# A change to a kernel

A Trainium2 kernel in raw Bass. Each change is traced through the code before it is run; then its result is given, and at the end why.

## The inputs

From the reference program:

~~~python
D_MODEL = 1024
BATCH = 1
SEQ = 512
DEPTH = 1
D_MIX = D_MODEL
ATTN_WIDTH = D_MIX // 2
SSM_WIDTH = D_MIX - ATTN_WIDTH
QK_NOPE_DIM = 128
QK_ROPE_DIM = 64
V_HEAD_DIM = 128
N_ATTN_HEADS = ATTN_WIDTH // V_HEAD_DIM
Q_RANK = D_MODEL // 4
KV_RANK = D_MODEL // 8
ROPE_THETA = 10000.0
Q_BLOCK = 128
SSM_GROUP_CH = 16
SSM_GROUPS = SSM_WIDTH // SSM_GROUP_CH
SSM_STATE = 64
DT_MIN = 1e-3
DT_MAX = 1e-1
EPS = 1e-6
SPLITS = (Q_RANK, KV_RANK, QK_ROPE_DIM, ATTN_WIDTH, SSM_WIDTH, SSM_WIDTH)
D_IN = sum(SPLITS)
DEPTH_2 = 2
HEAD_DIM = 64
N_NSA_HEADS = 8
N_NSA_KV = 2
NSA_GROUP = N_NSA_HEADS // N_NSA_KV
N_FOX_HEADS = 8
MIX_WIDTH = (N_NSA_HEADS + N_FOX_HEADS) * HEAD_DIM
N_BRANCH = 3
CMP_LEN = 32
CMP_STRIDE = 16
CMP_HIDDEN = 256
SEL_BLOCK = 64
SEL_TOPK = 16
WINDOW = 512
SEL_Q_BLOCK = 32
ROPE_THETA_2 = 500000.0
ROPE_DIMS = HEAD_DIM // 4
D_FF = 4 * D_MODEL
NORM_EPS = 1e-6
NEG_INF = -1e30
FORCED_SCORE = 1e4
NSA_Q_COLS = N_NSA_HEADS * HEAD_DIM
def setup_inputs(seed=0):
    out = dict(first_inputs(seed))
    for name, value in second_inputs(seed + 1).items():
        if name != "x":
            out[name + "_2"] = value
    return out
def setup_inputs(seed=0):
    import zlib
    import numpy as np
    out = dict(_drawn_inputs(seed))
    spreads = {}
    factors = {'s5_lam_re': 200.0,
     'b_glu': 8.0,
     'b_nsa_gate_2': 36.326,
     'cmp_pos_k_2': 8.0,
     'cmp_b1_k_2': 64.0,
     'cmp_b2_k_2': 200.0,
     'cmp_b1_v_2': 8.0,
     'cmp_b2_v_2': 6.528,
     's5_lam_im': 24.896,
     's5_log_dt': 26.168,
     's5_b_re': 34.376,
     's5_b_im': 34.432,
     's5_c_re': 34.008,
     's5_c_im': 34.472}
    for name, (base, spread) in spreads.items():
        noise = np.random.default_rng([zlib.crc32(name.encode()), seed]).standard_normal(out[name].shape)
        drawn = base * np.exp(spread * noise) if base else spread * noise
        out[name] = __import__('jax').numpy.asarray(drawn.astype(out[name].dtype))
    for name, factor in factors.items():
        out[name] = (out[name] * factor).astype(out[name].dtype)
    return out
~~~

## The kernel

This version passes the check below. Parts that the changes do not touch are left out, as marked.

~~~python
from contextlib import ExitStack
from collections import namedtuple
import numpy as np
import concourse.bass as bass
from concourse import mybir
F32 = mybir.dt.float32
F32R = mybir.dt.float32r
I32 = mybir.dt.int32
ALU = mybir.AluOpType
ACT = mybir.ActivationFunctionType
AX_X = mybir.AxisListType.X
P = 128
SEQ = 512
D = 1024
T = SEQ // P
KD = D // P
EPS = 1e-6
Q_RANK, KV_RANK, ROPE1 = 256, 128, 64
H1, NOPE, VD = 4, 128, 128
WIDE = 512
G, CH, ST = 32, 16, 64
L = 8
NC = SEQ // L
NQ, GQ = 4, 8
# ... lines 25 to 68 left out
    half = HD // 4 // 2
# ... lines 70 to 76 left out
def swap_matrix(block, half, sign=1.0):
# ... lines 78 to 111 left out
ONE_SEMS = (
    "par_in par_ps par dt_e par_exp "
    "u_ps u_sb uT_ps uT gs_ps gs za_ps za_sq za_rstd zn znT_ps znT ga_ps ga "
    "bglu_in angle trig rope_done "
    "bc_in cT_ps cT b_bar m1 m1T_ps w1T m3 tap_ps tap_sb taps toep st_ps turn_sb tables turned state y_ps yp "
    "ge geT_ps geT glu_ps glu_x glu_s glu_y mixer_sq mixer_rstd ssm_o "
    "latent_ps score_hi rq score_lo v1 "
    "a_s_ps a_min a_exp a_pT_ps a_pT a_o_ps a_o at_o "
    "m1ix_ps mix1_act m1ix wo_lo").split()
# ... lines 121 to 127 left out
DQ = 2 * GQ
NK = L + 1
def one_units(a, unit, colblock, quad, t_blocks, sem):
# ... lines 131 to 133 left out
    quad("gs", [((0, 512), t_blocks(w, (c_gs, c_gs + 512)))], sem.gs_ps, T)
    quad("za", [((0, 448), t_blocks(w, (c_q, 448)))], sem.za_ps, T)
    quad("ga", [((0, 512), t_blocks(w, (c_ga, c_ga + 512)))], sem.ga_ps, T)
# ... lines 137 to 144 left out
    for half in range(2):
        quad(f"wo{half}", [((0, 512), t_blocks(a["w_out"][0], (512 * half, 512 * half + 512)))], sem.out_ps, 6 + 2 * half)
def build(nc, a, out, first=True, second=True):
# ... lines 148 to 160 left out
    with ExitStack() as ctx:
        sem = namedtuple("Semaphores", names)(*[ctx.enter_context(nc.semaphore("s_" + n)) for n in names])
# ... lines 163 to 172 left out
        WR = sb("WR", NS, 1024)
# ... lines 174 to 182 left out
        neghalf = sb("neghalf", T)
# ... lines 184 to 247 left out
        R_PRE1, R_QN, R_KVN, R_AO, R_SO = 0, 8, 10, 11, 15
# ... lines 249 to 459 left out
        def norm_rstd(pool, v, t):
# ... lines 461 to 463 left out
            pool_link(nc.gpsimd.tensor_scalar(ms[:, t:t + 1], ss[:, t:t + 1], 1.0 / D, EPS, ALU.mult, ALU.add))
            nc.gpsimd.tensor_tensor(rstd[:, t:t + 1], ms[:, t:t + 1], neghalf[:, 0:1], ALU.pow).then_inc(sem.rstd, 1)
# ... lines 466 to 483 left out
        def norm_evacuate_one(engine, queue, t, half):
            i = 2 * t + half
            queue.wait_ge(sem.xT, i + 1)
            for k in range(4):
                src = ps[norm_bank(0, t, half)][:, P * k:P * k + P].rearrange("p (c i) -> p i c", i=L)
                dst = HT[:, 4 * half + k, :].rearrange("p (i c) -> p i c", i=L)[:, :, t * (P // L):(t + 1) * (P // L)]
# ... lines 490 to 537 left out
        def post_factor(pool, w, t):
            pool.wait_ge(sem.post_sq, 8 * w + order_of(w).index((t, 1)) + 1)
            if w:
                pool.wait_ge(sem.x_new, T * (w - 1) + t + 1)
            pool_link(nc.gpsimd.tensor_tensor(pms[:, t:t + 1], pss[:, t, 0:1], pss[:, t, 1:2], ALU.add))
            pool_link(nc.gpsimd.tensor_scalar(pms[:, t:t + 1], pms[:, t:t + 1], 1.0 / D, EPS, ALU.mult, ALU.add))
            nc.gpsimd.tensor_tensor(prstd[:, t:t + 1], pms[:, t:t + 1], neghalf[:, 0:1], ALU.pow)\
# ... lines 545 to 552 left out
        def post_add(dve, w, t):
            dve.wait_ge(sem.post_rstd, T * w + t + 1)
            dve.wait_ge(sem.post_y, 8 * w + order_of(w).index((t, 1)) + 1)
# ... lines 556 to 622 left out
        def dve_link(ins, eng=nc.vector):
            chains["dve"] += 1
            ins.then_inc(sem.dve_chain, 1)
            eng.wait_ge(sem.dve_chain, chains["dve"])
        def pool_link(ins, eng=nc.gpsimd):
            chains["pool"] += 1
            ins.then_inc(sem.pool_chain, 1)
            eng.wait_ge(sem.pool_chain, chains["pool"])
# ... lines 631 to 634 left out
        if first:
            GA, GS = carve(0, T, WIDE), carve(2048, T, WIDE)
            ZT = carve(4096, 4, SEQ)
            YP = carve(6144, T, WIDE)
# ... lines 639 to 643 left out
            M1 = carve(15616, DQ, L * CH)
# ... lines 645 to 647 left out
            CC, SS_ = carve(19840, DQ, NC), carve(20864, DQ, NC)
# ... lines 649 to 665 left out
            TN = nc.alloc_sbuf_tensor_at("TN", [P, DQ * NC], F32, offset=at_ff)[:].rearrange("p (g c) -> p g c", g=DQ)
            DEC = [BIG[:, 8192:8704], nc.alloc_sbuf_tensor_at("DEC1", [P, GQ * NC], F32, offset=at_ff + 4 * 1024)[:]]
            C8, S8 = (v.rearrange("p (g n) -> p g n", n=L) for v in (cos2, sin2))
# ... lines 669 to 674 left out
            QR, V1 = carve(12288, 2, SEQ), carve(13312, T, WIDE)
            COS1, SIN1 = BIG[:, 15360:15872], BIG[:, 15872:16384]
            O1 = carve(16384, T, WIDE)
            PR1, PT1 = carve(18432, 2, SEQ), carve(19456, 2, SEQ)
            YG, GT_ = carve(20480, T, WIDE), carve(22528, 4, SEQ)
            GTMP, BGLU = carve(24576, 2, WIDE), BIG[:, 25600:26112]
# ... lines 681 to 692 left out
            ass, ams, ars = sb("ass", 2, T), sb("ams", T), sb("ars", 2, T)
# ... lines 694 to 718 left out
        def one_pe(pe):
# ... lines 720 to 733 left out
            def gs(m, k_from=0, k_to=KD):
                if k_from == 0:
                    pe.wait_ge(*((sem.dt_e, 2), (sem.hT, 8), (sem.uT, 4), (sem.uT, 4))[m])
                natural("gs", BANK_GS[m], m, 512, sem.gs_ps, k_from, k_to)
            def za(m, k_from=0, k_to=KD):
                if k_from == 0:
                    pe.wait_ge(sem.gs, m + 1)
                natural("za", BANK_ZA[m], m, 448, sem.za_ps, k_from, k_to)
            def zT(m):
                pe.wait_ge(sem.zn, m + 1)
                for k in range(4):
                    last = nc.tensor.transpose(ps[BANK_ZA[m]][:, P * k:P * k + P], ZN[:, m % 2, P * k:P * k + P], ident[:])
                last.then_inc(sem.znT_ps, 1)
            def ga(m, k_from=0, k_to=KD):
                if k_from == 0:
                    pe.wait_ge(*((sem.znT, 1), (sem.znT, 2), (sem.znT, 3), (sem.ga, 1))[m])
                natural("ga", BANK_GA[m], m, 512, sem.ga_ps, k_from, k_to)
            for m in range(T):
                natural("u", m, m, 512, sem.u_ps)
            s5_pe_c(pe, 0)
            turn_rows(pe)
            pe.wait_ge(sem.u_sb, T)
            for b in range(4):
                for g in range(8):
                    last = nc.tensor.transpose(ps[b][:, NC * g:NC * g + NC], U8[:, 8 * b + g, :], ident[0:NC, 0:NC])
                last.then_inc(sem.uT_ps, 1)
            gs(0, 0, 2)
            pe.wait_ge(sem.uT, 4)
            s5_pe_front(pe, 0, 0)
            gs(0, 2, 4)
# ... lines 764 to 813 stand in the diff
            attention_pe(pe)
            mix_pe(pe)
        def s5_pe_c(pe, q):
            pe.wait_ge(sem.bc_in, N_BC * (q + 1))
            if q:
                pe.wait_ge(sem.tap_sb, q)
            for j in range(4):
                last = nc.tensor.transpose(ps[4][:, P * j:P * j + P], CN[:, j, :], ident[:])
            last.then_inc(sem.cT_ps, 1)
        def s5_pe_front(pe, q, d):
            pe.wait_ge(sem.m1, 2 * q + d + 1)
            if q:
                pe.wait_ge(sem.turned, 4 * q)
            for b in (2 * d, 2 * d + 1):
# ... lines 828 to 840 left out
        def s5_pe_taps(pe, q):
            pe.wait_ge(sem.m3, 2 * q + 2)
            pe.wait_ge(sem.cT, q + 1)
            pe.wait_ge(sem.b_bar, q + 1)
            for b in range(2):
                for part in range(3):
                    for j in range(4):
                        g = 4 * b + j
                        rows = slice(32 * j, 32 * j + CH)
                        lo, hi = ps[4][rows, 240 * b:240 * b + P], ps[4][rows, 240 * b + P:240 * b + 240]
                        if part == 0:
                            last = nc.tensor.matmul(lo, BB[:, GQ + g, :], M3[:, GQ + g, CH:NK * CH], start=True, stop=True)
                        elif part == 1:
                            last = nc.tensor.matmul(lo[:, P - CH:P], BB[:, g, :], M3[:, g, 0:CH], start=False, stop=True,
                                                    skip_group_check=True)
                        else:
                            last = nc.tensor.matmul(hi, BB[:, g, :], M3[:, g, CH:L * CH], start=True, stop=True)
            last.then_inc(sem.tap_ps, 1)
        def s5_pe_outputs(pe, q):
            pe.wait_ge(sem.toep, 128 * (q + 1))
            pe.wait_ge(sem.turned, 4 * (q + 1))
            if q:
                pe.wait_ge(sem.yp, q)
            for j in range(GQ // 2):
                for part in range(3):
                    for i in range(2):
# ... lines 867 to 873 left out
                        else:
                            last = nc.tensor.matmul(y, SV[:, GQ + g, 1:NC + 1], M3[:, GQ + g, 0:L * CH], start=False, stop=True,
# ... lines 876 to 894 left out
        def latent_pe(pe):
            wq = arrived(pe, "uq")
            pe.wait_ge(sem.turned, 4 * NQ)
            pe.wait_ge(sem.znT, T)
            for h in range(H1):
                if h == 2:
                    pe.wait_ge(sem.ga, 3)
# ... lines 902 to 911 left out
                last.then_inc(sem.latent_ps, 1)
            wk = arrived(pe, "ukv")
            for h in range(H1):
                pe.wait_ge(sem.score_lo, h + 1)
                nc.tensor.matmul(ps[h][:], wk[:, 256 * h:256 * h + P], ZT[:, 2, :], start=True, stop=True).then_inc(sem.latent_ps, 1)
            for r in range(3):
                if r == 0:
                    pe.wait_ge(sem.ga, T)
                else:
                    pe.wait_ge(sem.rq, r)
                nc.tensor.matmul(ps[ROPE_BANK[r]][:], swap1[:], KRT if r == 0 else QR[:, r - 1, :], start=True, stop=True)\
                    .then_inc(sem.latent_ps, 1)
            wvv = wk.rearrange("p (h c) -> p h c", h=H1)[:, :, NOPE:NOPE + VD]
            for m in range(T):
# ... lines 926 to 932 stand in the diff
            pe.wait_ge(sem.v1, T)
            pe.wait_ge(sem.score_lo, 2 * H1 + 1 + H1)
            for u in range(NU1 + 4):
                if u < NU1:
                    h, m = u // T, u % T
                    if u >= 3:
                        pe.wait_ge(sem.a_exp, u - 2)
                    tok = slice(P * m, P * m + P)
                    product(ps[u % 3][:], [QN_R[:, h, tok], QN_LO[:, h, tok]], [KN_R[:, h, :], KN_LO[h]], True, False)
                    o = 64 * (h % 2)
                    nc.tensor.matmul(ps[u % 3][:], QS[:, h, tok], KR_HL[:, 0, :], start=False, stop=False)
                    nc.tensor.matmul(ps[u % 3][:], QS[o:o + 64, h, tok], KR_HL[o:o + 64, 1, :], start=False, stop=True)\
                        .then_inc(sem.a_s_ps, 1)
# ... lines 946 to 955 left out
                if u in SSM_TURN:
                    m = SSM_TURN.index(u)
                    pe.wait_ge(sem.ssm_o, m + 1)
                    if m:
                        pe.wait_ge(sem.m1ix, m)
                    for k in range(4):
                        last = nc.tensor.transpose(ps[7][:, P * k:P * k + P], YG[:, m, P * k:P * k + P], ident[:])
                    last.then_inc(sem.m1ix_ps, 1)
                w = u - 3
                if 0 <= w < NU1:
                    h, m = w // T, w % T
                    pe.wait_ge(sem.a_pT, w + 1)
                    if m == 0 and h >= 2:
                        pe.wait_ge(sem.a_o, h - 1)
                    for b in range(T):
# ... lines 971 to 977 stand in the diff
            return WO_HI[i][:], WR_R[:, u.slot + pair, :], WR[:, u.slot + pair, :], u
        def wo_hi(act, i):
            hi, lo, whole, u = wo_parts(i)
            act.wait_ge(wring[u.slot], u.landed)
            nc.scalar.activation(hi, whole, ACT.Copy).then_inc(sem.mix1_act, 1)
        def wo_lo(pool, i):
            hi, lo, whole, u = wo_parts(i)
            pool.wait_ge(sem.mix1_act, WO_HI_COUNT[i])
            nc.gpsimd.tensor_tensor(lo, whole, hi.bitcast(F32), ALU.subtract).then_inc(sem.wo_lo, 1)
        def mix1_parts(v, m, k0):
            return v[:, k0:k0 + 4, :].rearrange("p k (c i) -> p k i c", i=L)[:, :, 2 * m:2 * m + 2, :]
        def mix1_hi(act, i, bank, row, k0):
            act.wait_ge(sem.m1ix_ps, i + 1)
            dst = mix1_parts(HT_R, i % T, k0)
            for k in range(4):
                last = nc.scalar.activation(dst[:, k, :, :], ps[bank][:, P * k:P * k + P].rearrange("p (i c) -> p i c", i=2), ACT.Copy,
                                            scale=cols[:, row + k:row + k + 1])
            last.then_inc(sem.mix1_act, 1)
        def mix_pe(pe):
            def half_product(e, k0):
                t, half = MIX_ORDER[e]
                for k in range(k0, k0 + 4):
                    i = WO_ORDER.index((half, k // 2))
                    pe.wait_ge(sem.wo_lo, i + 1)
# ... lines 1002 to 1009 left out
            for m in range(T):
                pe.wait_ge(sem.at_o, m + 1)
# ... lines 1012 to 1025 left out
        TT2 = nc.vector.tensor_tensor
# ... lines 1027 to 1055 left out
        def one_params(dve):
# ... lines 1057 to 1081 left out
            while n < L:
# ... lines 1083 to 1094 left out
        def one_phases(dve):
            _, UC, US, EA = one_params_names()
            nc.vector.tensor_copy(DECAY, EA[:, L, :])
            step = lambda s: [(W_LOW, W_HIGH)[s // 3][:, 256 * (s % 3) + P * i:256 * (s % 3) + P * i + P] for i in range(2)]
            c, w = step(0)
            nc.vector.tensor_copy(c.rearrange("p (a g) -> p a g", a=2), UC[:, L, None, :].to_broadcast([P, 2, DG]))
            nc.vector.tensor_copy(w[:, 0:DG], US[:, L, :])
            dve_link(TS(w[:, DG:], US[:, L, :], -1.0, None, ALU.mult))
# ... lines 1103 to 1109 left out
            both = cs2[:].rearrange("p (a n) -> p a n", n=L)
# ... lines 1111 to 1147 left out
        def s5_weights(dve, q):
            if q:
                dve.wait_ge(sem.m1T_ps, 4 * q)
            for d in range(2):
                s5_inputs(q, d).then_inc(sem.m1, 1)
                dve.wait_ge(sem.m1, 2 * q + d + 1)
        def s5_inputs(q, d):
            step = slice(L - 1, None, -1) if d == 0 else slice(0, L)
# ... lines 1156 to 1158 left out
            ar, ai = (by_group(v, q, d)[:, :, step][:, :, :, None].to_broadcast([P, GQ, L, CH]) for v in (AR, AI))
            bb, bw = (v[:, b_, None, :].to_broadcast([P, GQ, L, CH]) for v in (BB, BW))
# ... lines 1161 to 1164 left out
        def s5_taps_basis(dve, q):
            dve.wait_ge(sem.uT_ps, 4)
            if q:
                dve.wait_ge(sem.y_ps, q)
            dve.wait_ge(sem.cT, q + 1)
            for d in range(2):
                s5_powers(q, d).then_inc(sem.m3, 1)
                dve.wait_ge(sem.m3, 2 * q + d + 1)
# ... lines 1173 to 1180 left out
            TT2(m, ar, c1, ALU.mult)
            dve_link(TT2(t, ai, c2, ALU.mult))
            return TT2(M3[:, b_, :].rearrange("p g n -> p (g n)"), M3[:, b_, :].rearrange("p g n -> p (g n)"),
                       TMP[:, 0:GQ * NK * CH], ALU.add)
        def s5_scans(dve, q):
            flat = lambda v: v.rearrange("p g c -> p (g c)")
            both = lambda d: slice(GQ * d, GQ * d + GQ)
            dve.wait_ge(sem.tables, 2 * q + 2)
            dve.wait_ge(sem.turn_sb, 4 * q + 2)
            TT2(flat(SA), flat(CC), psum[:, 0:2, :].rearrange("p a n -> p (a n)"), ALU.mult)
            dve_link(TT2(flat(TN), flat(TN), flat(SS_), ALU.mult))
            TT2(flat(TN), flat(SA), flat(TN), ALU.add).then_inc(sem.turned, 2)
            dve.wait_ge(sem.turned, 4 * q + 2)
            for d in range(2):
# ... lines 1195 to 1213 stand in the diff
            for t in range(T):
                norm_evacuate_one(nc.vector, dve, t, 0)
                if t + 2 < T:
                    norm_scale(dve, 0, t + 2)
            one_rates(dve)
            one_params(dve)
            one_phases(dve)
            s5_b_bar(dve, 0)
            s5_weights(dve, 0)
# ... lines 1223 to 1231 stand in the diff
                    s5_b_bar(dve, q + 1)
# ... lines 1233 to 1240 stand in the diff
            dve_link(TS(ang, ANG[:, 1, :], col[:, 0:1], None, ALU.mult))
            reduce_angle(ang, ROT[:, 0, :], ROT[:, 1, :]).then_inc(sem.angle, 1)
            for h in range(H1):
                dve.wait_ge(sem.score_hi, h + 1)
                nc.vector.scalar_tensor_tensor(QN_LO[:, h, :], ps[h][:], -SCALE1, QN_R[:, h, :].bitcast(F32), ALU.mult, ALU.subtract)\
                    .then_inc(sem.score_lo, 1)
            dve.wait_ge(sem.trig, NK + 4)
            TS(SIN1, SIN1, col[:, 1:2], None, ALU.mult).then_inc(sem.angle, 1)
            dve.wait_ge(sem.angle, 2)
            for h in range(H1):
                dve.wait_ge(sem.score_hi, H1 + h + 1)
                TT2(KN_LO[h], ps[h][:], KN_R[:, h, :].bitcast(F32), ALU.subtract).then_inc(sem.score_lo, 1)
            def rope_lo(r):
                if r == 0:
# ... lines 1255 to 1285 left out
            for u in range(NU1 + 4):
                if u < NU1:
                    dve.wait_ge(sem.a_s_ps, u + 1)
                    if u >= 4:
                        dve.wait_ge(sem.a_exp, u - 3)
                    nc.vector.tensor_reduce(mn[:, u % 4:u % 4 + 1], ps[u % 3][:], AX_X, ALU.min).then_inc(sem.a_min, 1)
                z = u - 2
                if 0 <= z < NU1:
                    dve.wait_ge(sem.a_pT_ps, z + 1)
                    if z >= 2:
                        dve.wait_ge(sem.a_o_ps, z - 1)
                    nc.vector.tensor_copy(PT1[:, z % 2, :], ps[3 + z % 2][:]).then_inc(sem.a_pT, 1)
                if 4 <= u < 4 + T:
                    m = u - 4
# ... lines 1300 to 1307 stand in the diff
                    dve.wait_ge(sem.a_exp, z + 1)
                    r = rg[:, h % 3, 0:4]
                    dve_link(nc.vector.reciprocal(r, rs[:, 4 * h:4 * h + 4]))
                    dve.wait_ge(sem.a_o_ps, z + 1)
                    for m in range(T):
                        last = TS(O1[:, m, P * h:P * h + P], ps[5 + h % 2][:, P * m:P * m + P], r[:, m:m + 1], None, ALU.mult)
# ... lines 1314 to 1320 stand in the diff
                mix1_copy(dve, 4 + m, AT_BANK[m], R_AO, 0)
            mix_to_norm_dve(dve, 0, HL_IN, lambda i: split_lo(dve, 0, i))
        def mix1_copy(dve, i, bank, row, k0):
            dve.wait_ge(sem.at_o if k0 == 0 else sem.ssm_o, T)
            dve.wait_ge(sem.mix1_act, MIX1_HI_COUNT[i])
            hi, lo = mix1_parts(HT_R, i % T, k0), mix1_parts(MIX1_LO, i % T, k0)
            for k in range(4):
                last = nc.vector.scalar_tensor_tensor(lo[:, k, :, :], ps[bank][:, P * k:P * k + P].rearrange("p (i c) -> p i c", i=2),
                                                      cols[:, row + k:row + k + 1], hi[:, k, :, :].bitcast(F32), ALU.mult, ALU.subtract)
            last.then_inc(sem.m1ix, 1)
        def glu_gate(dve, m):
            dve.wait_ge(sem.glu_s, m + 1)
            TT2(YG[:, m, :], YG[:, m, :], GTMP[:, m % 2, :], ALU.mult).then_inc(sem.glu_y, 1)
        def one_act(act, post_gain):
# ... lines 1335 to 1348 left out
            def decays(q):
                act.wait_ge(sem.par, 2)
                if q:
                    act.wait_ge(sem.state, 2 * q)
# ... lines 1353 to 1357 left out
            def phases_head(q):
                act.wait_ge(sem.par, 2)
                if q:
                    act.wait_ge(sem.turned, 4 * q)
                mine = lambda v: four(v)[:, :, GQ * q:GQ * q + GQ, :]
                nc.scalar.activation(four(CC)[:, :, :, 0:8], mine(C8), ACT.Copy)
                nc.scalar.activation(four(SS_)[:, :, :, 0:8], mine(S8), ACT.Copy).then_inc(sem.tables, 1)
            for m in range(T):
                if m == 3:
                    phases_head(0)
# ... lines 1368 to 1373 left out
            def turned_c(q):
                act.wait_ge(sem.cT_ps, q + 1)
                if q:
                    act.wait_ge(sem.m3, 2 * q)
                nc.scalar.activation(C1_.rearrange("p a n -> p (a n)"), ps[4][:, 0:256], ACT.Copy, scale=col[:, 3:4])
                nc.scalar.activation(C2_.rearrange("p a n -> p (a n)"), ps[4][:, 256:512], ACT.Copy, scale=-1.0).then_inc(sem.cT, 1)
# ... lines 1380 to 1387 left out
            def states_turned(q):
                for d in range(2):
                    act.wait_ge(sem.st_ps, 2 * q + d + 1)
                    if q:
                        act.wait_ge(sem.turned, 4 * q)
                    src = ps[d][:].rearrange("p (g c) -> p g c", g=GQ)
                    nc.scalar.activation(TN[0:ST, GQ * d:GQ * d + GQ, :], src[ST:P], ACT.Copy)
                    nc.scalar.activation(TN[ST:P, GQ * d:GQ * d + GQ, :], src[0:ST], ACT.Copy, scale=-1.0).then_inc(sem.turn_sb, 1)
            def sums_turned(q, d):
                act.wait_ge(sem.state, 2 * q + d + 1)
                src = SA[:, GQ * d:GQ * d + GQ, :]
                nc.scalar.activation(TN[0:ST, GQ * d:GQ * d + GQ, :], src[ST:P], ACT.Copy)
                nc.scalar.activation(TN[ST:P, GQ * d:GQ * d + GQ, :], src[0:ST], ACT.Copy, scale=-1.0).then_inc(sem.turn_sb, 1)
            def taps_out(q):
                act.wait_ge(sem.tap_ps, q + 1)
                for j in range(4):
# ... lines 1404 to 1422 stand in the diff
                    for half in range(2):
                        src = ps[5][NC * half:NC * half + NC, :].rearrange("p (j m i n) -> p i m j n", j=4, m=T, i=2)
                        c = CH * GQ * q
                        dst = YP[NC * i:NC * i + NC, :, c:c + CH * GQ].rearrange("p m (j h n) -> p h m j n", j=4, h=2)
                        last = nc.scalar.activation(dst[:, half, :, :, :], src[:, i, :, :, :], ACT.Copy)
                last.then_inc(sem.yp, 1)
            def gs(m):
                act.wait_ge(sem.gs_ps, m + 1)
                nc.scalar.activation(GS[:, m, :], ps[BANK_GS[m]][:], ACT.Silu).then_inc(sem.gs, 1)
            def ga(m):
                act.wait_ge(sem.ga_ps, m + 1)
                nc.scalar.activation(GA[:, m, :], ps[BANK_GA[m]][:], ACT.Silu).then_inc(sem.ga, 1)
            def za(m):
                act.wait_ge(sem.za_ps, m + 1)
                src, z = ps[BANK_ZA[m]], ZN[:, m % 2, :]
                if m:
                    act.wait_ge(sem.za_rstd, m)
                act_link(nc.scalar.activation(JUNK_Z[:, 0:256], src[:, 0:256], ACT.Square, accum_out=zss[:, 0:1]))
                nc.scalar.activation(JUNK_Z[:, 0:128], src[:, 256:384], ACT.Square, accum_out=zss[:, 1:2]).then_inc(sem.za_sq, 1)
                act.wait_ge(sem.za_sq, m + 1)
                if m >= 2:
                    act.wait_ge(sem.znT_ps, m - 1)
                nc.scalar.activation(z[:, 384:448], src[:, 384:448], ACT.Copy)
                nc.scalar.activation(z[:, 448:512], src[:, 384:448], ACT.Copy)
                act.wait_ge(sem.za_rstd, m + 1)
                nc.scalar.activation(z[:, 0:256], src[:, 0:256], ACT.Copy, scale=zrs[:, m, 0:1])
                nc.scalar.activation(z[:, 256:384], src[:, 256:384], ACT.Copy, scale=zrs[:, m, 1:2]).then_inc(sem.zn, 1)
            def zT(m):
                act.wait_ge(sem.znT_ps, m + 1)
                src = ps[BANK_ZA[m]]
                for k in range(4):
                    last = nc.scalar.activation(ZT[:, k, P * m:P * m + P], src[:, P * k:P * k + P], ACT.Copy,
                                                scale=cols[:, R_QN + k:R_QN + k + 1] if k < 3 else 1.0)
                last.then_inc(sem.znT, 1)
            turned_c(0)
            for b in range(4):
                act.wait_ge(sem.uT_ps, b + 1)
                nc.scalar.activation(UT[:, 8 * b:8 * b + 8, :], ps[b][:].rearrange("p (g c) -> p g c", g=8), ACT.Copy).then_inc(sem.uT, 1)
# ... lines 1461 to 1509 stand in the diff
            nc.scalar.activation(SIN1, ROT[:, 0, :], ACT.Sin).then_inc(sem.trig, 1)
            nc.scalar.activation(COS1, ROT[:, 1, :], ACT.Sin).then_inc(sem.trig, 1)
            act.wait_ge(sem.yp, NQ)
            nc.scalar.activation(YG, YP, ACT.Gelu_apprx_tanh).then_inc(sem.ge, 1)
            for h in range(H1):
                act.wait_ge(sem.latent_ps, h + 1)
                nc.scalar.activation(QN_R[:, h, :], ps[h][:], ACT.Copy, scale=-SCALE1).then_inc(sem.score_hi, 1)
            for r in range(2):
                act.wait_ge(sem.latent_ps, H1 + r + 1)
                nc.scalar.activation(QR[:, r, :], ps[4 + r][:], ACT.Copy, scale=-SCALE1).then_inc(sem.rq, 1)
            for h in range(H1):
                act.wait_ge(sem.latent_ps, H1 + 2 + h + 1)
                nc.scalar.activation(KN_R[:, h, :], ps[h][:], ACT.Copy).then_inc(sem.score_hi, 1)
# ... lines 1523 to 1536 left out
            for m in range(T):
                act.wait_ge(sem.glu_x, m + 1)
                nc.scalar.activation(GTMP[:, m % 2, :], GTMP[:, m % 2, :], ACT.Sigmoid).then_inc(sem.glu_s, 1)
            for u in range(NU1):
                act.wait_ge(sem.a_min, u + 1)
                if u >= 2:
                    act.wait_ge(sem.a_pT_ps, u - 1)
                nc.scalar.activation(PR1[:, u % 2, :], ps[u % 3][:], ACT.Exp, bias=mn[:, u % 4:u % 4 + 1], scale=-1.0,
                                     accum_out=rs[:, u:u + 1]).then_inc(sem.a_exp, 1)
                if 1 <= u <= T:
                    m = u - 1
                    act.wait_ge(sem.glu_y, m + 1)
                    if m:
                        act.wait_ge(sem.mixer_sq, m)
# ... lines 1551 to 1558 stand in the diff
            for m in range(T):
                act.wait_ge(sem.a_o, H1 + m)
                act.wait_ge(sem.mixer_sq, T + m)
                nc.scalar.activation(JUNK1, O1[:, m, :], ACT.Square, accum_out=ass[:, 1, m:m + 1]).then_inc(sem.mixer_sq, 1)
            wo_hi(act, 6)
            wo_hi(act, 7)
# ... lines 1565 to 1570 stand in the diff
            def za(m):
                pool.wait_ge(sem.za_sq, m + 1)
                pool_link(nc.gpsimd.tensor_scalar(zms[:, 0:1], zss[:, 0:1], 1.0 / Q_RANK, EPS, ALU.mult, ALU.add))
                pool_link(nc.gpsimd.tensor_scalar(zms[:, 1:2], zss[:, 1:2], 1.0 / KV_RANK, EPS, ALU.mult, ALU.add))
                nc.gpsimd.tensor_tensor(zrs[:, m, :], zms, neghalf[:, 0:2], ALU.pow).then_inc(sem.za_rstd, 1)
            def taps(q):
                pool.wait_ge(sem.dt_e, 2)
                pool.wait_ge(sem.tap_sb, q + 1)
                pool_link(nc.gpsimd.tensor_tensor(DK, ident[0:CH, None, 0:CH].to_broadcast([CH, GQ, CH]),
                                                  DT_[:, GQ * q:GQ * q + GQ, None].to_broadcast([CH, GQ, CH]), ALU.mult))
                nc.gpsimd.tensor_tensor(KT[:, :, P - CH:P], KT[:, :, P - CH:P], DK, ALU.add).then_inc(sem.taps, 1)
            taps(0)
            taps(1)
# ... lines 1584 to 1600 stand in the diff
        PAIRS = [(kind, j) for j in range(NH // 2) for kind in ("sel", "win")] + [("fox", j) for j in range(NH // 2)]
        def group_of(u):
            pair = u // 4
            return pair // 2 if pair < NH else pair - NH // 2
        def last_unit(group):
            return 8 * group + 7 if group < NH // 2 else 4 * (group + NH // 2) + 3
        def q_of(kind, h, t):
            tok = slice(P * t, P * t + P)
            if kind == "fox":
                return fq[0:HD + 2, h, tok]
            o = HD * (h % 2)
            return qrT[o:o + HD, h // 2, tok]
        def k_of(kind, h, n):
            if kind == "fox":
# ... lines 1615 to 1922 left out
        def two_act(act, l, post_gain):
# ... lines 1924 to 2010 left out
            for u in range(NU2 + 4):
# ... lines 2012 to 2030 left out
                if u == NU2 + 3:
                    post_gain(w0, a["g_post_mix_2"][l:l + 1, :])
                if u in MIX_HI:
                    mix_hi(MIX_HI.index(u))
                if u in OUT_SPLITS:
                    split_hi(act, l, J_OUT + OUT_SPLITS.index(u))
# ... lines 2037 to 2105 left out
            post_gain(w0 + 1, a["g_post_mlp_2"][l:l + 1, :])
# ... lines 2107 to 2134 left out
        def two_dve(dve, l):
# ... lines 2136 to 2258 left out
            for u in range(NU2 + 6):
# ... lines 2260 to 2270 left out
                if u - 1 in OUT_SPLITS:
                    split_lo(dve, l, J_OUT + OUT_SPLITS.index(u - 1))
# ... lines 2273 to 2371 left out
        def two_pool(pool, l):
# ... lines 2373 to 2410 left out
            for u in range(NU2):
                scale_unit(u)
                if u in MIX_LO:
                    mix_lo(MIX_LO.index(u))
# ... lines 2415 to 2417 left out
            for p in range(NPAIR):
                if p:
                    part = lambda i: U_ALL[p % 3][:, 256 * i:256 * i + 256]
                    pool.wait_ge(sem.u_act, N_ACT * l + 5 * p + 3)
                    pool_link(nc.gpsimd.tensor_tensor(part(S1), A21_[:, p % 2, :], part(A22), ALU.add))
                    pool_link(nc.gpsimd.tensor_tensor(part(S2), part(S1), part(A11), ALU.subtract))
# ... lines 2424 to 2432 left out
            for f in range(F_PLAIN, NF):
                pool.wait_ge(sem.u_act, N_ACT * l + relu_number(f))
                r, i = relu[f % 2], f - F_PLAIN
                pool_link(nc.gpsimd.tensor_tensor(r, r, r, ALU.mult))
                pool.wait_ge(sem.prod, step_done(l, 19 if i < 3 else NSTEP - 1))
                pool_link(nc.gpsimd.tensor_copy(uT_hi[:, i, :], r))
# ... lines 2439 to 2465 left out
        if first:
            vectors1 += [(R_PRE1, a["pre_norm_g"][0]), (R_QN, a["q_norm_g"][0]), (R_KVN, a["kv_norm_g"][0]),
                        (R_AO, a["attn_out_g"][0]), (R_SO, a["ssm_out_g"][0])]
# ... lines 2469 to 2518 left out
        def _(sp):
# ... lines 2520 to 2523 left out
            for u in units:
                if u.name == "za":
# ... lines 2526 to 2529 left out
                if u.name == "ga":
# ... lines 2531 to 2533 left out
                if u.name == "glu":
                    sp.wait_ge(sem.small_in, N_EARLY)
                    sp.wait_ge(sem.turned, 4 * NQ)
# ... lines 2537 to 2561 left out
        def _(pool):
            nc.gpsimd.memset(neghalf[:], -0.5).then_inc(sem.const_set, 1)
# ... lines 2564 to 2577 left out
        def _(act):
            act.dma_start(ident[:], a["c_ident"]).then_inc(sem.consts_in, 16)
            def post_gain(w, src):
                if w:
                    act.wait_ge(sem.post_y, 8 * w)
                act.dma_start(postg[:], src.to_broadcast([P, D])).then_inc(sem.postgain_in, 16)
            if first:
                load_rows(act, rows1, vectors1)
                one_act(act, post_gain)
            if second:
                act.wait_ge(sem.cols_ready, B1 + 1)
                act.wait_ge(sem.small_in, N_SMALL)
                for l in range(DEPTH):
                    two_act(act, l, post_gain)
# ... lines 2592 to 2625 left out
_INS = ["x", "positions", "pre_norm_g", "w_in", "q_norm_g", "w_uq", "kv_norm_g", "w_ukv", "attn_out_g",
        "s5_lam_re", "s5_lam_im", "s5_log_dt", "s5_b_re", "s5_b_im", "s5_c_re", "s5_c_im", "s5_d",
        "w_glu", "b_glu", "ssm_out_g", "w_out", "post_norm_g",
# ... lines 2629 to 2648 left out
~~~

## The check

Each version is built for the chip and then run in the instruction-level simulator with its race detector on. The run must end, and the outputs must be finite and agree with the reference within bounds. A version can fail by a data race, a semaphore race, a deadlock, NaN or inf, wrong values, a read of memory that it has not written, or a refusal by the build. The simulator fills memory that was never written with NaN and refuses most reads of bytes that still belong to an earlier tile. The race detector takes semaphore waits and drains, with what follows from them, as order. Queue order serves between TensorE's matmuls and transposes, except in the row-tile case below; on another engine it does not order a compute instruction's write after an earlier compute instruction's read, whatever the distance. It also counts as data races, when nothing orders them, two engines on one PSUM bank and 32-partition quadrant, reads included; two matmuls from different row tiles of one tiling mode into one bank and quadrant; and two Pool instructions in which different Q7 cores both read or both write the same 16 partitions, the cores being counted from each operand's start partition. A wait on an engine's compute instruction covers its earlier compute instructions. Most reads of SBUF or PSUM bytes last written under another tensor's name are refused, padding included.

## Change 1, to the kernel above

~~~diff
--- before.py
+++ after.py
@@ -764,50 +764,50 @@
             s5_pe_front(pe, 0, 1)
             gs(0, 4, 6)
             s5_pe_states(pe, 0)
+            s5_pe_taps(pe, 0)
             gs(0, 6, 8)
-            gs(1, 0, 2)
-            s5_pe_taps(pe, 0)
-            gs(1, 2, 8)
+            gs(1)
             gs(2)
+            gs(3, 0, 3)
             s5_pe_outputs(pe, 0)
+            s5_pe_c(pe, 1)
             s5_pe_front(pe, 1, 0)
-            s5_pe_c(pe, 1)
-            gs(3, 0, 2)
+            gs(3, 3, 6)
             s5_pe_front(pe, 1, 1)
-            gs(3, 2, 4)
+            gs(3, 6, 8)
             s5_pe_states(pe, 1)
-            gs(3, 4, 8)
             za(0, 0, 3)
             s5_pe_taps(pe, 1)
             za(0, 3, 8)
             za(1)
-            za(2, 0, 3)
+            zT(0)
+            za(2)
+            za(3, 0, 2)
             s5_pe_outputs(pe, 1)
-            zT(0)
+            zT(1)
+            s5_pe_c(pe, 2)
             s5_pe_front(pe, 2, 0)
-            s5_pe_c(pe, 2)
-            za(2, 3, 5)
+            za(3, 2, 5)
             s5_pe_front(pe, 2, 1)
-            za(2, 5, 8)
+            za(3, 5, 8)
             s5_pe_states(pe, 2)
-            za(3, 0, 4)
-            zT(1)
-            za(3, 4, 8)
+            zT(2)
+            ga(0, 0, 2)
             s5_pe_taps(pe, 2)
-            ga(0)
-            zT(2)
-            ga(1, 0, 5)
+            ga(0, 2, 8)
+            zT(3)
+            ga(1)
+            ga(2, 0, 4)
             s5_pe_outputs(pe, 2)
+            s5_pe_c(pe, 3)
             s5_pe_front(pe, 3, 0)
-            s5_pe_c(pe, 3)
-            zT(3)
-            ga(1, 5, 8)
+            ga(2, 4, 6)
             s5_pe_front(pe, 3, 1)
-            ga(2, 0, 2)
+            ga(2, 6, 8)
             s5_pe_states(pe, 3)
-            ga(2, 2, 8)
+            ga(3, 0, 2)
             s5_pe_taps(pe, 3)
-            ga(3)
+            ga(3, 2, 8)
             s5_pe_outputs(pe, 3)
             latent_pe(pe)
             glu_pe(pe)
@@ -926,7 +926,7 @@
                 pe.wait_ge(sem.score_lo, H1 + m + 1)
                 nc.tensor.matmul(ps[m][:], ZT[:, 2, P * m:P * m + P], wvv, start=True, stop=True).then_inc(sem.latent_ps, 1)
         NU1 = H1 * T
-        SSM_TURN, SSM_COPY = (9, 11, 13, 15), (10, 12, 14, 16)
+        SSM_TURN, SSM_HI, SSM_LO = (6, 9, 12, 15), (7, 10, 13), (8, 11, 14, 17)
         AT_BANK = (2, 3, 7, 6)
         def attention_pe(pe):
             pe.wait_ge(sem.geT, T)
@@ -971,7 +971,7 @@
                         last = nc.tensor.matmul(ps[5 + h % 2][:, P * m:P * m + P], PT1[:, w % 2, P * b:P * b + P],
                                                 V1[:, b, P * h:P * h + P], start=(b == 0), stop=(b == T - 1))
                     last.then_inc(sem.a_o_ps, 1)
-        WO_HI_COUNT, MIX1_HI_COUNT = (1, 2, 3, 4, 9, 10, 11, 12), (5, 6, 7, 8, 13, 14, 15, 16)
+        WO_HI_COUNT, MIX1_HI_COUNT = (1, 2, 3, 5, 9, 10, 11, 12), (4, 6, 7, 8, 13, 14, 15, 16)
         def wo_parts(i):
             half, pair = WO_ORDER[i]
             u = by_name[f"wo{half}"]
@@ -1195,19 +1195,19 @@
                 nc.vector.tensor_tensor_scan(flat(SA[:, both(d), :]), DEC[d], flat(TN[:, both(d), :]), 0.0, ALU.mult, ALU.add)\
                     .then_inc(sem.state, 1)
         def s5_main(dve, q):
-            flat = lambda v, d: v[:, GQ * d:GQ * d + GQ, :].rearrange("p g c -> p (g c)")
             of = lambda v, d: v[:, GQ * d:GQ * d + GQ, :]
             states = lambda d: SV[:, GQ * d:GQ * d + GQ, 1 - d:NC + 1 - d]
             rotated = lambda d: states(d)[:, :, ::-1] if d else states(d)
             if q:
                 dve.wait_ge(sem.y_ps, q)
+            dve.wait_ge(sem.state, 2 * q + 2)
             for d in range(2):
-                dve.wait_ge(sem.state, 2 * q + d + 1)
-                dve.wait_ge(sem.turn_sb, 4 * q + d + 3)
                 TT2(rotated(d), of(CC, d), of(SA, d), ALU.mult)
-                dve_link(TT2(flat(TN, d), flat(TN, d), flat(SS_, d), ALU.mult))
+            dve.wait_ge(sem.turn_sb, 4 * q + 4)
+            dve_link(TT2(TN.rearrange("p g c -> p (g c)"), TN.rearrange("p g c -> p (g c)"), SS_.rearrange("p g c -> p (g c)"), ALU.mult))
+            for d in range(2):
                 TT2(rotated(d), rotated(d), of(TN, d), ALU.subtract).then_inc(sem.turned, 1)
-                dve.wait_ge(sem.turned, 4 * q + d + 3)
+            dve.wait_ge(sem.turned, 4 * q + 4)
         def one_dve(dve):
             norm_scale(dve, 0, 0)
             norm_scale(dve, 0, 1)
@@ -1223,9 +1223,9 @@
             dve.wait_ge(sem.xT, 2 * T)
             nc.vector.memset(SV[:, 0:GQ, 0:1], 0.0)
             nc.vector.memset(SV[:, GQ:DQ, NC:NC + 1], 0.0)
+            s5_taps_basis(dve, 0)
             s5_phases(dve, 0)
             copy_cols(dve)
-            s5_taps_basis(dve, 0)
             for q in range(NQ):
                 s5_scans(dve, q)
                 if q + 1 < NQ:
@@ -1233,8 +1233,8 @@
                 s5_main(dve, q)
                 if q + 1 < NQ:
                     s5_weights(dve, q + 1)
+                    s5_taps_basis(dve, q + 1)
                     s5_phases(dve, q + 1)
-                    s5_taps_basis(dve, q + 1)
             dve.wait_ge(sem.small_in, N_EARLY)
             ang = ANG[:, 0, :]
             dve_link(nc.vector.tensor_copy(ANG[:, 1, :].rearrange("p (i c) -> p i c", i=L), POS.rearrange("p (c i) -> p i c", i=L)))
@@ -1300,8 +1300,8 @@
                     dve.wait_ge(sem.mixer_rstd, m + 1)
                     nc.vector.scalar_tensor_tensor(YG[:, m, :], YG[:, m, :], ars[:, 0, m:m + 1], GS[:, m, :], ALU.mult, ALU.mult)\
                         .then_inc(sem.ssm_o, 1)
-                if u in SSM_COPY:
-                    mix1_copy(dve, SSM_COPY.index(u), 7, R_SO, 4)
+                if u in SSM_LO:
+                    mix1_copy(dve, SSM_LO.index(u), 7, R_SO, 4)
                 z = u - 4
                 if z >= 0 and z % 4 == 3:
                     h = z // 4
@@ -1314,7 +1314,7 @@
                         if m == T - 1 or h == H1 - 1:
                             last.then_inc(sem.a_o, 1)
             for m in range(T):
-                dve.wait_ge(sem.mixer_rstd, T + m + 1)
+                dve.wait_ge(sem.mixer_rstd, T + m // 2 + 1)
                 nc.vector.scalar_tensor_tensor(O1[:, m, :], O1[:, m, :], ars[:, 1, m:m + 1], GA[:, m, :], ALU.mult, ALU.mult)\
                     .then_inc(sem.at_o, 1)
             for m in range(T):
@@ -1404,19 +1404,13 @@
                     last = nc.scalar.activation(KT.rearrange("p (b j) n -> p j b n", j=4)[:, j, :, :],
                                                 ps[4][32 * j:32 * j + CH, 0:480].rearrange("p (b n) -> p b n", b=2), ACT.Copy)
                 last.then_inc(sem.tap_sb, 1)
-            def toeplitz(q, half):
+            def toeplitz(q):
                 act.wait_ge(sem.taps, q + 1)
                 if q:
                     act.wait_ge(sem.y_ps, q)
-                for i in range(4 * half, 4 * half + 4):
+                for i in range(L):
                     c = CH * (L - 1 - i)
                     act.dma_start(TT[CH * i:CH * i + CH, :, :], KT[:, :, c:c + P]).then_inc(sem.toep, 16)
-            def middle(q):
-                taps_out(q)
-                sums_turned(q, 0)
-                toeplitz(q, 0)
-                sums_turned(q, 1)
-                toeplitz(q, 1)
             def outputs(q):
                 act.wait_ge(sem.y_ps, q + 1)
                 for i in range(2):
@@ -1461,49 +1455,61 @@
             weights_turned(0, 0)
             weights_turned(0, 1)
             states_turned(0)
+            taps_out(0)
             gs(0)
-            middle(0)
+            toeplitz(0)
+            sums_turned(0, 0)
+            sums_turned(0, 1)
             gs(1)
             gs(2)
+            phases_head(1)
             outputs(0)
-            phases_head(1)
+            turned_c(1)
             weights_turned(1, 0)
-            turned_c(1)
             weights_turned(1, 1)
+            gs(3)
             states_turned(1)
             decays(1)
-            gs(3)
-            middle(1)
+            taps_out(1)
             za(0)
+            toeplitz(1)
+            sums_turned(1, 0)
+            sums_turned(1, 1)
+            zT(0)
             za(1)
+            phases_head(2)
             outputs(1)
-            phases_head(2)
+            zT(1)
+            za(2)
+            turned_c(2)
             weights_turned(2, 0)
-            turned_c(2)
-            zT(0)
             weights_turned(2, 1)
+            za(3)
             states_turned(2)
+            zT(2)
             decays(2)
-            za(2)
-            zT(1)
-            middle(2)
-            za(3)
+            taps_out(2)
+            toeplitz(2)
+            sums_turned(2, 0)
+            sums_turned(2, 1)
+            zT(3)
+            post_gain(0, a["post_norm_g"])
             ga(0)
-            zT(2)
+            phases_head(3)
             outputs(2)
-            phases_head(3)
+            ga(1)
+            turned_c(3)
             weights_turned(3, 0)
-            turned_c(3)
-            zT(3)
             weights_turned(3, 1)
             states_turned(3)
             decays(3)
-            ga(1)
-            post_gain(0, a["post_norm_g"])
-            middle(3)
             ga(2)
+            taps_out(3)
+            toeplitz(3)
+            sums_turned(3, 0)
+            sums_turned(3, 1)
+            ga(3)
             outputs(3)
-            ga(3)
             act.wait_ge(sem.turned, 4 * NQ)
             act.dma_start(BGLU, a["b_glu"].to_broadcast([P, WIDE])).then_inc(sem.bglu_in, 16)
             act.wait_ge(sem.angle, 1)
@@ -1551,8 +1557,8 @@
                     nc.scalar.activation(JUNK1, YG[:, m, :], ACT.Square, accum_out=ass[:, 0, m:m + 1]).then_inc(sem.mixer_sq, 1)
                 if 5 <= u < 9:
                     wo_hi(act, u - 5)
-                if u in SSM_COPY:
-                    mix1_hi(act, SSM_COPY.index(u), 7, R_SO, 4)
+                if u in SSM_HI:
+                    mix1_hi(act, SSM_HI.index(u), 7, R_SO, 4)
             mix1_hi(act, 3, 7, R_SO, 4)
             wo_hi(act, 4)
             wo_hi(act, 5)
@@ -1565,6 +1571,10 @@
             for m in range(T):
                 mix1_hi(act, 4 + m, AT_BANK[m], R_AO, 0)
             mix_to_norm_act(act, 0, mixed(0), HL_IN, lambda i: split_hi(act, 0, i))
+        def mixer_rstd(pool, o, m0, m1):
+            pool.wait_ge(sem.mixer_sq, T * o + m1)
+            pool_link(nc.gpsimd.tensor_scalar(ams[:, m0:m1], ass[:, o, m0:m1], 1.0 / WIDE, EPS, ALU.mult, ALU.add))
+            nc.gpsimd.tensor_tensor(ars[:, o, m0:m1], ams[:, m0:m1], neghalf[:, 0:m1 - m0], ALU.pow).then_inc(sem.mixer_rstd, 1)
         def one_pool(pool):
             for t in range(T):
                 norm_rstd(pool, 0, t)
@@ -1584,17 +1594,17 @@
             za(0)
             za(1)
             za(2)
+            za(3)
             taps(2)
-            za(3)
             taps(3)
-            for o in range(2):
-                for m in range(T):
-                    pool.wait_ge(sem.mixer_sq, T * o + m + 1)
-                    pool_link(nc.gpsimd.tensor_scalar(ams[:, m:m + 1], ass[:, o, m:m + 1], 1.0 / WIDE, EPS, ALU.mult, ALU.add))
-                    nc.gpsimd.tensor_tensor(ars[:, o, m:m + 1], ams[:, m:m + 1], neghalf[:, 0:1], ALU.pow).then_inc(sem.mixer_rstd, 1)
-                if o == 0:
-                    for i in range(6):
-                        wo_lo(pool, i)
+            for m in range(T):
+                mixer_rstd(pool, 0, m, m + 1)
+            pool.wait_ge(sem.ssm_o, T)
+            for i in range(6):
+                wo_lo(pool, i)
+            mixer_rstd(pool, 1, 0, 2)
+            mixer_rstd(pool, 1, 2, 4)
+            pool.wait_ge(sem.at_o, T)
             wo_lo(pool, 6)
             wo_lo(pool, 7)
             mix_to_norm_pool(pool, 0, HL_IN)
~~~

### Trace

1. The diff, in order.
- PE list: `s5_pe_taps(pe, 0)` moves up; gs/za/zT/ga pieces regrouped; `s5_pe_c(q)` now directly after `s5_pe_outputs(q-1)`. Bank 4, gs/za/ga banks, banks 0-3 and 5; sems tap_sb, cT, zn, znT.
- SSM_TURN becomes (6,9,12,15); SSM_HI (7,10,13); SSM_LO (8,11,14,17): bank 7, m1ix_ps, mix1_act, m1ix.
- WO_HI_COUNT and MIX1_HI_COUNT swap 4 and 5.
- s5_main: one TN*SS_ product over both directions.
- one_dve: s5_taps_basis before s5_phases.
- DVE: at_o waits `T + m // 2 + 1`.
- ACT: middle() dissolved; toeplitz(q) does all 8 DMAs; call order changed; post_gain earlier.
- Pool: mixer_rstd helper, batched for o=1; waits on ssm_o and at_o; za(3) before taps(2).

2. PE list, first trip. gs(0,4,6), states(0), taps(0), gs(0,6,8), gs(1), gs(2), gs(3,0,3), outputs(0), c(1). taps(0) waits m3 >= 2, cT >= 1, b_bar >= 1; DVE gives m3 in taps_basis(0), which needs uT_ps 4 and cT 1, both earlier. ACT then runs taps_out(0) (tap_ps 1), gs(0) (gs_ps 1), toeplitz(0) (taps 1 from Pool), sums. outputs(0) needs toep 128 and turned 4; turned needs turn_sb 4 from the sums. No cycle.

3. Bank 4. c(1) waits `sem.tap_sb, q` = 1, so ACT has read the taps before the transposes write. taps(1) waits cT 2, after turned_c(1) has read bank 4. Closed for each q by those two waits.

4. gs(3,0,3) now precedes outputs(0). Could it overwrite a bank ACT still reads? gs waits are (dt_e 2, hT 8, uT 4, uT 4), with no sem.gs. BANK_GS is left out. za(m) waits only gs m+1, which fits four separate banks reused index by index; ga(0..2) wait znT 1..3 and ga(3) waits ga 1 in the same style. No printed line shows a shared gs bank; nothing further can be claimed.

5. Middle trip, q=1. ACT: phases_head(1) (turned 4), outputs(0) (y_ps 1), turned_c(1) (cT_ps 2, m3 2), weights_turned(1,0), (1,1), gs(3), states_turned(1). PE: c(1), front(1,0) (m1 3), gs(3,3,6), front(1,1), gs(3,6,8), states(1). gs_ps 4 comes before states(1), so ACT's gs(3) is met. DVE: main(0), weights(1), taps_basis(1) waiting y_ps 1 and cT 2, phases(1). cT 2 needs only c(1). taps(1) gets m3 4. ACT za(0) sits between taps_out(1) and toeplitz(1): za_ps 1 comes from za(0,3,8) after taps(1); Pool's za(0) follows taps(1), which needs tap_sb 2, already given. Closes.

6. q=2. PE runs zT(0) (zn 1) before outputs(1), with toep 256. ACT gives zn 1 in za(0), before toeplitz(1). ACT za(3) waits za_ps 4, met by za(3,5,8) before states(2); za_rstd 4 comes from Pool za(3), now before taps(2). Had Pool kept taps(2) first, it would need tap_sb 3, which ACT gives after za(3): the move of za(3) on Pool is what prevents a cycle. zT(2) on ACT needs znT_ps 3, issued after states(2) with zn 3 given. ga(0) needs znT 1.

7. Last trip, q=3. ga(2,6,8) precedes states(3), so ACT ga(2) (ga_ps 3) before taps_out(3) is met. ga(3,0,2) waits ga 1, given before outputs(2). ga(3,2,8) follows taps(3) and ACT's ga(3) follows the sums. outputs(3) needs toep 512, turned 16, yp 3. All reachable.

8. Buffers under the new ACT order. KT: taps_out(q+1) needs tap_ps q+2; PE issues taps(q+1) after outputs(q), which waited for `toep` 128(q+1), so the DMAs have read KT. TT: toeplitz waits y_ps q. Columns reach c=112, 112+128 = 240, KT's width. ZN[m%2]: za(2) waits znT_ps 1 and za(3) waits 2. zss is guarded by za_rstd m. ga(m) writes after znT m+1, so ACT has read the transposes.

9. s5_main. turn_sb per q: two from states, two from sums, so 4q+4 means all halves of TN are written. SA is read after state 2q+2, the last scan. dve_link covers the preceding writes of rotated(d), so the subtract may read and write in place. turned rises 2+1+1 = 4 per q and the final wait is 4q+4. SA's rewrite in the next scans follows turn_sb 4q+4, ACT's last read. ACT overwrites TN d=0 only after state 2q+1, the scan that read it.

10. taps_basis before phases. M3 is protected by y_ps q. After the basis DVE waits m3, covering TMP. Question: do scans read CC/SS_ before the phases' last write lands, now that no basis stands between? scans wait tables and turn_sb, both ACT's, and queue order on VectorE does not make a read after write safe, as the Trainium skill's DRAIN warning says. The body of s5_phases is left out, so whether its last instruction is linked is not visible; it stays a risk, not a finding.

11. Bank 7. mix1_act order on ACT: wo_hi0 =1, wo_hi1 =2, u=7 wo_hi2 =3 then mix1_hi0 =4, u=8 wo_hi3 =5, u=10 =6, u=13 =7, mix1_hi3 =8, wo_hi4,5 =9,10, wo_hi6,7 =11,12, then 13..16. Both count tuples agree.

12. Attention deadlock. PE u=6 waits ssm_o 1 (DVE u=4). PE u=9 waits m1ix 1 from DVE u=8, which needs ssm_o 4 (given at u=4..7), a_s_ps 9 (PE u=8) and mix1_act 4 (ACT u=7, needing m1ix_ps 1 from PE u=6). PE u=12 needs DVE u=11 and ACT u=10; u=15 needs DVE u=14 and ACT u=13. DVE u=17 needs mix1_act 8, after PE u=15; the loop ends at u=19. Closes.

13. Bank 7 three units earlier against the GLU: ssm_o 1 follows mixer_rstd 1, mixer_sq 1 and ACT's glu_x 4, so all GLU sums have been read. MIX1_LO's earlier writes still wait ssm_o T.

14. Pool. Does mixer_rstd(1,0,2) overwrite ams while an o=0 pow reads it? `pool.wait_ge(sem.ssm_o, T)` follows DVE's mixer_rstd waits 1..4, so those pows are done. The two batches write separate columns. mixer_sq thresholds are 6 and 8; ACT reaches both without at_o. mixer_rstd becomes 5, 6; DVE waits 5,5,6,6. neghalf has T=4 columns and 2 are read; every operand is in SBUF. The at_o wait precedes wo_lo 6, after both factors are given: no cycle.

15. Weighing: no printed line yields a fault. The riskiest new access visible is the earlier bank 7 transpose at u=6, closed by ssm_o; the hidden residues include BANK_GS and the tail of s5_phases. The forecast is a pass.

Verdict before the run: it passes the check (chance of passing: 75 in 100).

### Result

The version passed the check. It also gave the right result on a Trainium2 chip.

## Why change 1 passed

A near version failed with a data race:

~~~text
RaceCondition: Single-core race (core 0)
READ(WR) without proper synchronization with prior op WRITE(WR_R_50) which is Pool instruction #51, but this READ is only synchronized with Pool instructions through #47.
Prior Instruction I-848 :  PL TensorTensor wait:S[s_mix1_act]>=4 out=[dt.float32r@WR_R_50_set+7168:[[8192, 128], [1, 1024]]] in=[dt.float32@WR_set+7168:[[8192, 128], [1, 1024]], dt.float32@WO_HI3_91_set:[[1024, 128], [1, 1024]]] op=AluOpType.subtract  update:S[s_wo_lo]++1
[cut]
~~~

From that version to this one:

~~~diff
--- before.py
+++ after.py
@@ -972,5 +972,5 @@
                                                 V1[:, b, P * h:P * h + P], start=(b == 0), stop=(b == T - 1))
                     last.then_inc(sem.a_o_ps, 1)
-        WO_HI_COUNT, MIX1_HI_COUNT = (1, 2, 3, 4, 9, 10, 11, 12), (5, 6, 7, 8, 13, 14, 15, 16)
+        WO_HI_COUNT, MIX1_HI_COUNT = (1, 2, 3, 5, 9, 10, 11, 12), (4, 6, 7, 8, 13, 14, 15, 16)
         def wo_parts(i):
             half, pair = WO_ORDER[i]
~~~

The easiest place to break is the shared count `mix1_act`. `wo_lo(pool, i)` reads `WO_HI[i]` and writes `WR_R[:, u.slot + pair, :]` in place over the `WR` bytes that `wo_hi(act, i)` reads. Its only wait on that read is `sem.mix1_act, WO_HI_COUNT[i]`.

In the ACT loop, u=5 and u=6 give 1 and 2. At u=7, `wo_hi` 2 gives 3 and then `mix1_hi` 0 gives 4, so `wo_hi` 3 at u=8 gives 5. The tuples `(1, 2, 3, 5, ...)` and `(4, 6, 7, 8, ...)` match that order.

The near version kept 4 for `wo_lo` 3. `mix1_hi` 0 meets that wait, and `ssm_o` 4 comes from DVE at u=7, so Pool can write before ACT's u=8 copy. The message names Pool's subtract on `WO_HI3` with `s_mix1_act>=4`, writing `WR_R` at offset 7168 against a `READ(WR)`; the reader is likely `wo_hi` 3. In the earlier kernel, `SSM_COPY` began at 10, after all four copies, so 4 was right.

The deciding rule, that a threshold must not fall below the producer's place among all increments, comes from the code. The message shows the breach.

The trace in hindsight. Step 11 decided it: its counts 1, 2, 3, 4 (`mix1_hi` 0), 5 (`wo_hi` 3), 6, 7, 8, 9 to 16 recount correctly against both tuples. It did not name the in-place `WR` overwrite that makes the number matter, and step 15 ranked the bank 7 transpose as riskier. One statement is false, without effect on the verdict: step 1 puts `s5_pe_c(q)` directly after `s5_pe_outputs(q-1)`, but for q=2 the diff has `zT(1)` between them. Step 10 rested on left-out lines: "both ACT's" is unsupported, because the printed `phases_head` adds one to `tables` per q while the scans wait for `2 * q + 2`. Step 4's bank doubt and step 13's GLU use of bank 7 also rest on left-out lines. The pass shows no checker fault from `BANK_GS`, or from the tail of `s5_phases`.

To carry over. When work moves between increments of a semaphore shared by several producers, recount every hard-coded threshold from the producing engine's new order. Check above all a consumer that overwrites in place what the counted instruction reads.
